# A change to a kernel

A Trainium2 kernel in Tile for eight cores. Each change is traced through the code before it is run; then its result is given, and at the end why.

## The inputs

From the reference program:

~~~python
D_MODEL = 2048
BATCH = 1
SEQ = 512
DEPTH = 1
GRID_W = 64
CTX_LEN = 256
HEAD_DIM = 128
A_Q_HEADS = 6
A_KV_HEADS = 2
B_Q_HEADS = 6
B_KV_HEADS = 2
CONV_CH = D_MODEL - (A_Q_HEADS + B_Q_HEADS) * HEAD_DIM
CONV_WIDTH = 3
WINDOW = 128
Q_BLOCK = 128
ROPE_BASE = 10000.0
ROPE_PAIRS = HEAD_DIM // 4
NORM_EPS = 1e-6
NEG_INF = -1e30
ATTN_SCALE = HEAD_DIM ** -0.5
FFN_HIDDEN = ((8 * D_MODEL + 3 * 256 - 1) // (3 * 256)) * 256
KV_W_A = A_KV_HEADS * HEAD_DIM
KV_W_B = B_KV_HEADS * HEAD_DIM
OFF_AK = 0
OFF_AV = OFF_AK + KV_W_A
OFF_BK = OFF_AV + KV_W_A
OFF_BV = OFF_BK + KV_W_B
KV_COLS = OFF_BV + KV_W_B
OFF_AQ = KV_COLS
OFF_BQ = OFF_AQ + A_Q_HEADS * HEAD_DIM
OFF_CONV = OFF_BQ + B_Q_HEADS * HEAD_DIM
IN_COLS = OFF_CONV + 3 * CONV_CH
N_MOD = 6
kernel_name = "hybrid_parallel_groups_dit_block"
_drawn_inputs = setup_float32
def setup_float32(seed: int = 0) -> dict:
    key = jax.random.key(0)
    ks = jax.random.split(key, 20)
    f32 = jnp.float32
    D, F, L = D_MODEL, FFN_HIDDEN, DEPTH
    def nrm(k, shape, scale):
        return jax.random.normal(k, shape, f32) * scale
    return {
        "x": nrm(ks[0], (BATCH, SEQ, D), 1.0),
        "c": nrm(ks[1], (BATCH, D), 1.0),
        "ctx": nrm(ks[2], (BATCH, CTX_LEN, D), 1.0),
        "c_ctx": nrm(ks[3], (D,), 1.0),
        "w_ada": nrm(ks[4], (L, D, N_MOD * D), D ** -0.5),
        "b_ada": nrm(ks[5], (L, N_MOD * D), 0.01),
        "g_mix_pre": 1.0 + nrm(ks[6], (L, D), 0.02),
        "g_mix_post": 1.0 + nrm(ks[7], (L, D), 0.02),
        "g_ffn_pre": 1.0 + nrm(ks[8], (L, D), 0.02),
        "g_ffn_post": 1.0 + nrm(ks[9], (L, D), 0.02),
        "w_in": nrm(ks[10], (L, D, IN_COLS), D ** -0.5),
        "q_norm": 1.0 + nrm(ks[11], (L, HEAD_DIM), 0.02),
        "k_norm": 1.0 + nrm(ks[12], (L, HEAD_DIM), 0.02),
        "sink": nrm(ks[13], (L, B_Q_HEADS), 1.0),
        "conv_w": nrm(ks[14], (L, CONV_WIDTH, CONV_CH), CONV_WIDTH ** -0.5),
        "w_out": nrm(ks[15], (L, D, D), D ** -0.5),
        "w_gate": nrm(ks[16], (L, D, F), D ** -0.5),
        "w_up": nrm(ks[17], (L, D, F), D ** -0.5),
        "w_down": nrm(ks[18], (L, F, D), F ** -0.5),
    }
def setup_float32(seed=0):
    import zlib
    import numpy as np
    out = dict(_drawn_inputs(seed))
    spreads = {}
    factors = {'b_ada': 3.278,
     'g_mix_pre': 3.392,
     'g_mix_post': 4.75,
     'g_ffn_pre': 4.723,
     'g_ffn_post': 58.927,
     'q_norm': 35.022,
     'k_norm': 102.883,
     'sink': 8.0}
    for name, (base, spread) in spreads.items():
        noise = np.random.default_rng([zlib.crc32(name.encode()), seed]).standard_normal(out[name].shape)
        drawn = base * np.exp(spread * noise) if base else spread * noise
        out[name] = __import__('jax').numpy.asarray(drawn.astype(out[name].dtype))
    for name, factor in factors.items():
        out[name] = (out[name] * factor).astype(out[name].dtype)
    return out
def setup_inputs():
    return {k: jnp.asarray(v).astype(jnp.bfloat16) for k, v in setup_float32(0).items()}
~~~

## The kernel

This version passes the check below.

~~~python
import numpy as np
import concourse.bass as bass
from concourse import mybir
F32, BF = mybir.dt.float32, mybir.dt.bfloat16
ACT = mybir.ActivationFunctionType
ALU = mybir.AluOpType
AX = mybir.AxisListType
C8 = ("core_a", "core_b", "hbm")
GROUPS = [list(range(8))]
EPS = 1e-6
SCALE = 128 ** -0.5
D = 2048
def input_shard_spec():
    return {
        "ctx": (None, "hbm", None),
        "g_mix_post": (None, C8),
        "g_ffn_pre": (None, C8),
        "g_ffn_post": (None, C8),
        "w_out": (None, None, C8),
        "w_gate": (None, None, ("core_a", "core_b")),
        "w_up": (None, None, ("core_a", "core_b")),
        "w_down": (None, None, C8),
    }
def rope_table():
    pos = np.arange(512)
    inv = np.power(np.float32(10000.0), -np.arange(32, dtype=np.float32) / np.float32(32)).astype(np.float32)
    ang = np.stack([pos // 64, pos % 64], axis=1).astype(np.float32)[:, :, None] * inv
    cos, sin = np.cos(ang), np.sin(ang)
    c = np.concatenate([cos, cos], axis=-1).reshape(512, 128)
    s = np.concatenate([-sin, sin], axis=-1).reshape(512, 128)
    both = np.stack([c, s], axis=1).reshape(2, 2, 128, 2, 128)
    return np.ascontiguousarray(both.transpose(0, 2, 1, 3, 4).reshape(256, 512)).astype(np.float32)
def mask_table(np_bf16):
    out = np.zeros((4, 128, 2, 2, 384), np.float32)
    i = np.arange(128)[:, None]
    for h in range(2):
        for qb in range(2):
            q = h * 256 + qb * 128 + i
            for hh in range(2):
                k = hh * 256 + np.arange(256)[None]
                out[2 + h, :, qb, hh, :256] = np.where(np.abs(q - k) <= 128, 0.0, -1e30)
    return out.reshape(512, 1536).astype(np_bf16)
def flag_table():
    out = np.zeros((8, 8), np.float32)
    for r in range(8):
        a = 1.0 if r < 4 else 0.0
        h = float(r & 1)
        out[r] = [a, 1.0 - a, h, 1.0 - h, a * -1e30, 0, 0, 0]
    return out
def kernel(tc, ins, outs):
    nc = tc.nc
    V, S, P, T = nc.vector, nc.scalar, nc.gpsimd, nc.tensor
    np_bf16 = mybir.dt.np(BF) if hasattr(mybir.dt, "np") else __import__("ml_dtypes").bfloat16
    rope_d = nc.inline_tensor(rope_table(), name="ropetab")
    mask_d = nc.inline_tensor(mask_table(np_bf16), name="masktab")
    flag_d = nc.inline_tensor(flag_table(), name="flagtab")
    ident_d = nc.inline_tensor(np.eye(128, dtype=np.float32), name="identtab")
    out = outs[0]
    pid = nc.partition_id()
    grp = pid // 2
    h = pid % 2
    typ = pid // 4
    class Group:
        def __init__(self, outs, n):
            self.cm = tc.collective(replica_groups=GROUPS, shared_outs=outs, sems=n)
            self.cc = self.cm.__enter__()
            self.i = 0
        def send(self, dst, src):
            f = " ".join("abcd"[: len(src.shape) - 1])
            sem = self.cc.sems[self.i]
            self.i += 1
            inc = self.cc.remote_dma_broadcast_einops(dst, src, remote_sem=sem, repeat=f"R p {f} -> S p R {f}")
            self.cc.wait_inc(sem, inc, acquire=[dst])
        def close(self):
            self.cm.__exit__(None, None, None)
    def opool(**k):
        cm = tc.sbuf_pool(bufs=1, **k)
        return cm, cm.__enter__()
    ms_cm = tc.manual_schedule()
    ms_cm.__enter__()
    p0_cm, p0 = opool(name="p0", side="left")
    a2_cm, a2 = opool(name="a2", side="left")
    a1_cm, a1 = opool(name="a1", side="right")
    ps_cm = tc.psum_pool(name="ps", bufs=1)
    ps = ps_cm.__enter__()
    def big(shape, dt=F32, name="big"):
        return ps.tile(shape, dt, tag="big", bufs=3, name=name)
    def acc(shape, dt=F32, name="acc"):
        return ps.tile(shape, dt, tag="acc", bufs=2, name=name)
    dma, adma = nc.sync.dma_start, nc.scalar.dma_start
    def gate(load, by):
        dep = mybir.DependencyInfo(mybir.DependencyClass.Sync, mybir.DependencyReason.DATA)
        tc.add_manual_dep(load.ins, by.ins.name, dep, reason="pace")
    modall = p0.tile([128, 8, 8], F32, name="modall")
    kvall = a2.tile([128, 8, 768], BF, name="kvall")
    sall = [p0.tile([128, 8, 8], F32, name=f"sall{q}") for q in range(2)]
    h2all = [p0.tile([128, 8, 512], BF, name=f"h2all{q}") for q in range(2)]
    g0 = Group([modall[:], kvall[:]], 2)
    row = lambda ap: ap.rearrange("(k p) -> k p", p=128)
    vr = p0.tile([32, 128], BF, name="vr")
    adma(out=vr[0:16], in_=row(ins["c"][0]))
    adma(out=vr[16:32], in_=row(ins["c_ctx"][:]))
    idf = p0.tile([128, 128], F32, name="idf")
    adma(out=idf[:], in_=ident_d[:])
    xt = [a1.tile([128, 2048], BF, tag="x", bufs=3, name=f"x{t}") for t in range(2)]
    def load_x(t):
        src = ins["ctx"][0] if t == 2 else ins["x"][0][bass.ds(h * 256 + t * 128, 128), :]
        for q in range(2):
            dma(out=xt[t][:, q * 1024 : q * 1024 + 1024], in_=src[:, q * 1024 : q * 1024 + 1024])
    load_x(0)
    adav = ins["w_ada"][0].rearrange("(k p) n -> p k n", p=128)
    def load_ada(c, step=4):
        t = a2.tile([128, 16, 256], BF, tag="ada", bufs=2, name=f"ada{c}")
        for k in range(0, 16, step):
            dma(out=t[:, k : k + step], in_=adav[:, k : k + step, bass.ds(pid * 256 + c * 2048, 256)])
        return t
    ada = {0: load_ada(0)}
    load_x(1)
    vr2 = p0.tile([53, 128], BF, name="vr2")
    bflat = ins["b_ada"][0].rearrange("(c n) -> c n", c=6)
    pd = nc.gpsimd.dma_start
    dma(out=vr2[0:16], in_=row(ins["g_mix_pre"][0]))
    for j in range(2):
        dma(out=vr2[32 + 6 * j : 38 + 6 * j], in_=bflat[:, bass.ds(pid * 256 + j * 128, 128)])
    dma(out=vr2[16:32], in_=ins["x"][0].rearrange("t (k p) -> t k p", p=128)[bass.ds(256 - h, 1), :, :].rearrange("o k p -> (o k) p"))
    for i, nm in enumerate(("g_mix_post", "g_ffn_pre", "g_ffn_post")):
        pd(out=vr2[44 + 2 * i : 46 + 2 * i], in_=row(ins[nm][0]))
    pd(out=vr2[50:53], in_=ins["conv_w"][0][:, bass.ds(grp * 128, 128)])
    ada[1] = load_ada(1)
    xt.append(a1.tile([128, 2048], BF, tag="x", bufs=3, name="x2"))
    load_x(2)
    nrm = a2.tile([128, 2, 128], BF, name="nrm")
    dma(out=nrm[:, 0, :], in_=ins["q_norm"][0].partition_broadcast(128))
    dma(out=nrm[:, 1, :], in_=ins["k_norm"][0].partition_broadcast(128))
    flg = p0.tile([128, 8], F32, name="flg")
    dma(out=flg[:], in_=flag_d[bass.ds(pid, 1), :].partition_broadcast(128).rearrange("p o f -> p (o f)"))
    FA, FB, FH, FL, NEGA = (flg[:, i : i + 1] for i in range(5))
    rope = a2.tile([128, 2, 2, 128], F32, name="rope")
    winv = ins["w_in"][0].rearrange("(k p) n -> p k n", p=128)
    wkv = a2.tile([128, 16, 256], BF, tag="w8", name="wkv")
    koff = typ * 512 + (grp % 2) * 128
    for k in range(0, 16, 4):
        for i in range(2):
            if (k, i) == (4, 0):
                dma(out=rope[:].rearrange("p a b c -> p (a b c)"), in_=rope_d[bass.ds(h * 128, 128), :])
            dma(out=wkv[:, k : k + 4, i * 128 : i * 128 + 128], in_=winv[:, k : k + 4, bass.ds(koff + 256 * i, 128)])
    snk = a2.tile([128, 3], BF, name="snk")
    dma(out=snk[:], in_=ins["sink"][:, bass.ds((grp % 2) * 3, 3)].partition_broadcast(128).rearrange("p o f -> p (o f)"))
    wq = a2.tile([128, 16, 384], BF, tag="w12", name="wq")
    for k in range(0, 16, 2):
        dma(out=wq[:, k : k + 2], in_=winv[:, k : k + 2, bass.ds(grp * 384 + 1024, 384)])
    xres = p0.tile([128, 2, 2, 256], BF, name="xres")
    for qb in range(2):
        for hh in range(2):
            r_ = hh * 256 + qb * 128
            dma(out=xres[:, qb, hh, :], in_=ins["x"][0][r_ : r_ + 128, bass.ds(pid * 256, 256)])
    msk = a2.tile([128, 2, 2, 384], BF, name="msk")
    dma(out=msk[:].rearrange("p a b c -> p (a b c)"), in_=mask_d[bass.ds((typ * 2 + h) * 128, 128), :])
    nhalf = p0.tile([128, 16], F32, name="nhalf")
    V.memset(nhalf[:], -0.5)
    ones = p0.tile([128, 128], F32, name="ones")
    V.memset(ones[:], 1.0)
    idb = p0.tile([128, 128], BF, name="idb")
    V.tensor_copy(idb[:], idf[:])
    def rsqrt_mean(dst, ssq, n, width):
        V.tensor_scalar(dst, ssq, 1.0 / n, EPS, op0=ALU.mult, op1=ALU.add)
        P.tensor_tensor(dst, dst, nhalf[:, 0:width], op=ALU.pow)
    vps = acc([128, 32], BF, name="vps")
    T.transpose(vps[:], vr[:], idb[0:32, 0:32])
    vt = p0.tile([128, 32], F32, name="vt")
    V.tensor_copy(vt[:], vps[:])
    th = p0.tile([128, 32], F32, name="th")
    S.activation(th[:], vt[:], ACT.Tanh, scale=0.5)
    V.scalar_tensor_tensor(th[:], th[:], 1.0, vt[:], op0=ALU.add, op1=ALU.mult)
    sc = p0.tile([128, 16, 2], BF, name="sc")
    V.tensor_scalar_mul(sc[:].rearrange("p k v -> p v k"), th[:].rearrange("p (v k) -> p v k", v=2), 0.5)
    xT = a1.tile([128, 16, 256], F32, name="xT")
    hT = a2.tile([128, 16, 386], BF, name="hT")
    junk = hT[:].rearrange("p a b -> p (a b)")[:, 0:2048]
    dhl = {}
    def x_ssq(t):
        ssq = a1.tile([128, 1], F32, name=f"ssq{t}")
        S.activation(junk, xt[t][:], ACT.Square, accum_out=ssq[:])
        dhl[t] = ssq
    def x_rstd(t):
        rs = a1.tile([128, 1], F32, name=f"rs{t}")
        rsqrt_mean(rs[:], dhl[t][:], D, 1)
        dhl[t] = rs
    def x_diag(t):
        rs = dhl[t]
        rh = a1.tile([128, 1], BF, name=f"rh{t}")
        V.tensor_copy(rh[:], rs[:])
        rl = a1.tile([128, 1], F32, name=f"rl{t}")
        V.tensor_sub(rl[:], rs[:], rh[:])
        dh = a1.tile([128, 128], BF, name=f"dh{t}")
        V.tensor_scalar_mul(dh[:], idf[:], rs[:])
        dl = a1.tile([128, 128], BF, name=f"dl{t}")
        V.tensor_scalar_mul(dl[:], idf[:], rl[:])
        dhl[t] = (dh, dl)
    def x_transpose(t):
        dh, dl = dhl[t]
        tps = []
        for half in range(2):
            tp = big([128, 8, 128], name="tp")
            for kk in range(8):
                k = half * 8 + kk
                T.matmul(tp[:, kk, :], lhsT=xt[t][:, k * 128 : (k + 1) * 128], rhs=dh[:], start=True, stop=False)
                T.matmul(tp[:, kk, :], lhsT=xt[t][:, k * 128 : (k + 1) * 128], rhs=dl[:], start=False, stop=True)
            tps.append(tp)
        return tps
    def x_copy(t, tps, on_act):
        for q in range(4):
            dst = xT[:, q * 4 : q * 4 + 4, t * 128 : (t + 1) * 128]
            src = tps[q // 2][:, (q % 2) * 4 : (q % 2) * 4 + 4, :]
            if q in on_act:
                S.copy(dst, src)
            else:
                V.tensor_copy(dst, src)
    mp = acc([128, 4, 2], name="mp")
    def mod_mm(ps_, i, c, j, v):
        for k in range(16):
            T.matmul(ps_[:, i, 0:v], lhsT=ada[c][:, k, j * 128 : (j + 1) * 128], rhs=sc[:, k, 0:v], start=(k == 0), stop=(k == 15))
    x_ssq(0)
    x_rstd(0)
    x_diag(0)
    mod_mm(mp, 0, 0, 0, 2)
    mod_mm(mp, 1, 0, 1, 2)
    tps0 = x_transpose(0)
    x_ssq(1)
    x_rstd(1)
    x_copy(0, tps0, (3,))
    x_diag(1)
    vps2 = acc([128, 53], BF, name="vps2")
    T.transpose(vps2[:], vr2[:], idb[0:53, 0:53])
    v2 = p0.tile([128, 53], F32, name="v2")
    V.tensor_copy(v2[:], vps2[:])
    gpre, xh = v2[:, 0:16], v2[:, 16:32]
    bad = v2[:, 32:44].rearrange("p (j c) -> p c j", j=2)
    mod_mm(mp, 2, 1, 0, 2)
    mod_mm(mp, 3, 1, 1, 2)
    mod = p0.tile([128, 2, 2, 2], F32, name="mod")
    for c in range(2):
        V.tensor_tensor(mod[:, c].rearrange("p v j -> p j v"), mp[:, 2 * c : 2 * c + 2, :], bad[:, c, :].unsqueeze(2).to_broadcast([128, 2, 2]), op=ALU.add)
    g0.send(modall[:], mod[:].rearrange("p a b c -> p (a b c)"))
    tps1 = x_transpose(1)
    x_ssq(2)
    x_copy(1, tps1, (3,))
    nw = a2.tile([128, 2, 128], F32, name="nw")
    P.tensor_scalar(nw[:], nrm[:], FA, FB, op0=ALU.mult, op1=ALU.add)
    cw = a2.tile([128, 2, 2, 128], F32, name="cw")
    sw = a2.tile([128, 2, 2, 128], F32, name="sw")
    def rope_table_of(w):
        for t in range(2):
            P.tensor_tensor(cw[:, w, t, :], rope[:, t, 0, :], nw[:, w, :], op=ALU.mult)
            for q in range(2):
                o4 = lambda ap, hf: ap.rearrange("p (a f e) -> p a f e", a=2, f=2)[:, :, hf, :]
                P.tensor_tensor(o4(sw[:, w, t, :], q), o4(rope[:, t, 1, :], q), o4(nw[:, w, :], 1 - q), op=ALU.mult)
    hj = a1.tile([128, 16], F32, name="hj")
    hs = a1.tile([128, 1], F32, name="hs")
    V.tensor_tensor_reduce(out=hj[:], in0=xh, in1=xh, scale=1.0, scalar=0.0, op0=ALU.mult, op1=ALU.add, accum_out=hs[:])
    x_rstd(2)
    s1 = p0.tile([128, 2, 16], F32, name="s1")
    for v in range(2):
        V.scalar_tensor_tensor(s1[:, v, :].rearrange("p (r j) -> p r j", j=2), modall[:, :, 4 + 2 * v : 6 + 2 * v], 1.0, gpre.rearrange("p (r j) -> p r j", j=2), op0=ALU.add, op1=ALU.mult)
    sh1 = lambda v, k: modall[:, k // 2, 2 * v + k % 2 : 2 * v + k % 2 + 1]
    def h_own(k):
        args = dict(scalar1=s1[:, 0, k : k + 1], scalar2=sh1(0, k), op0=ALU.mult, op1=ALU.add)
        if k in (2, 5, 8, 10, 13):
            S.activation(hT[:, k, 0:256], xT[:, k, 0:256], ACT.Identity, scale=s1[:, 0, k : k + 1], bias=sh1(0, k))
        elif k in (12, 14, 15):
            P.tensor_scalar(hT[:, k, 0:256], xT[:, k, 0:256], **args)
        else:
            V.tensor_scalar(hT[:, k, 0:256], xT[:, k, 0:256], **args)
    for k in range(3):
        h_own(k)
    x_diag(2)
    tps2 = x_transpose(2)
    for k in range(3, 16):
        h_own(k)
    for k in (0, 4, 1, 5, 2, 6, 3, 7, 8, 12, 9, 13, 10, 14, 11, 15):
        src = tps2[k // 8][:, k % 8, :]
        if k // 4 in (1, 3):
            S.activation(hT[:, k, 257:385], src, ACT.Identity, scale=s1[:, 1, k : k + 1], bias=sh1(1, k))
        else:
            V.tensor_scalar(hT[:, k, 257:385], src, s1[:, 1, k : k + 1], sh1(1, k), op0=ALU.mult, op1=ALU.add)
    rope_table_of(1)
    hps = acc([128, 1], name="hps")
    T.matmul(hps[:], lhsT=ones[:], rhs=hs[:], start=True, stop=True)
    hr = a1.tile([128, 1], F32, name="hr")
    rsqrt_mean(hr[:], hps[:], D, 1)
    xhn = a1.tile([128, 16], F32, name="xhn")
    V.scalar_tensor_tensor(xhn[:], xh, hr[:], s1[:, 0, :], op0=ALU.mult, op1=ALU.mult)
    V.tensor_tensor(hT[:, :, 256].rearrange("p (r j) -> p r j", j=2), xhn[:].rearrange("p (r j) -> p r j", j=2), modall[:, :, 0:2], op=ALU.add)
    a1_cm.__exit__(None, None, None)
    o_cm, op = opool(name="o", side="right", reuse_waits="tile")
    cols = [slice(0, 128), slice(128, 256), slice(257, 385)]
    def qk_post(psum, nh, w, t, dst):
        sq = op.tile([128, 128], BF, tag="sqj", bufs=1, name="sqj")
        ss = a2.tile([128, 3], F32, tag="qss", bufs=3, name="qss")
        for i in range(nh):
            S.activation(sq[:], psum[:, i, :], ACT.Square, accum_out=ss[:, i : i + 1])
        t1 = op.tile([128, 3, 128], F32, tag="t1", bufs=2, name="t1")
        rsqrt_mean(ss[:, 0:nh], ss[:, 0:nh], 128, nh)
        if t == 2:
            V.tensor_tensor(t1[:, 0:nh, :], psum, nw[:, w, :].unsqueeze(1).to_broadcast([128, nh, 128]), op=ALU.mult)
        else:
            t2 = op.tile([128, 3, 128], F32, tag="t2", bufs=1, name="t2")
            V.tensor_tensor(t1[:, 0:nh, :], psum, cw[:, w, t, :].unsqueeze(1).to_broadcast([128, nh, 128]), op=ALU.mult)
            f = lambda ap, hf: ap.rearrange("p n (a f e) -> p n a f e", a=2, f=2)[:, :, :, hf, :]
            for q in range(2):
                swv = sw[:, w, t, :].rearrange("p (a f e) -> p a f e", a=2, f=2)[:, :, q, :]
                if nh == 1:
                    V.tensor_tensor(f(t2[:, 0:1, :], q)[:, 0], f(psum, 1 - q)[:, 0], swv, op=ALU.mult)
                else:
                    V.tensor_tensor(f(t2[:, 0:nh, :], q), f(psum, 1 - q), swv.unsqueeze(1).to_broadcast([128, nh, 2, 32]), op=ALU.mult)
            V.tensor_tensor(t1[:, 0:nh, :], t1[:, 0:nh, :], t2[:, 0:nh, :], op=ALU.add)
        V.tensor_scalar(ss[:, 0:nh], ss[:, 0:nh], FA, FB, op0=ALU.mult, op1=ALU.add)
        for i in range(nh):
            S.activation(dst[:, i, :], t1[:, i, :], ACT.Copy, scale=ss[:, i : i + 1])
    kvm = a2.tile([128, 768], BF, name="kvm")
    kva = big([128, 2, 512], name="kva")
    kvc = acc([128, 256], name="kvc")
    for k in range(16):
        for t in range(3):
            T.matmul(kvc[:] if t == 2 else kva[:, t, 0:256], lhsT=hT[:, k, cols[t]], rhs=wkv[:, k, :], start=(k == 0), stop=(k == 15))
    sq = op.tile([128, 128], BF, tag="sqj", bufs=1, name="sqj")
    ss = a2.tile([128, 3], F32, tag="qss", bufs=3, name="qss")
    for t in range(3):
        S.activation(sq[:], kvc[:, 0:128] if t == 2 else kva[:, t, 0:128], ACT.Square, accum_out=ss[:, t : t + 1])
    t1 = op.tile([128, 3, 128], F32, tag="t1", bufs=2, name="t1")
    t2 = op.tile([128, 2, 128], F32, tag="t2", bufs=1, name="t2")
    V.tensor_tensor(t1[:, 0:2, :], kva[:, :, 0:128], cw[:, 1], op=ALU.mult)
    f4 = lambda ap, hf: ap.rearrange("p n (a f e) -> p n a f e", a=2, f=2)[:, :, :, hf, :]
    V.tensor_tensor(f4(t2[:], 0), f4(kva[:, :, 0:128], 1), f4(sw[:, 1], 0), op=ALU.mult)
    rsqrt_mean(ss[:], ss[:], 128, 3)
    V.tensor_tensor(f4(t2[:], 1), f4(kva[:, :, 0:128], 0), f4(sw[:, 1], 1), op=ALU.mult)
    V.tensor_tensor(t1[:, 2, :], kvc[:, 0:128], nw[:, 1, :], op=ALU.mult)
    V.tensor_tensor(t1[:, 0:2, :], t1[:, 0:2, :], t2[:], op=ALU.add)
    V.tensor_scalar(ss[:], ss[:], FA, FB, op0=ALU.mult, op1=ALU.add)
    S.copy(kvm[:, 384:640].rearrange("p (t n) -> p t n", t=2), kva[:, :, 128:256])
    S.copy(kvm[:, 640:768], kvc[:, 128:256])
    kn = a2.tile([128, 3, 128], BF, name="kn")
    for t in range(3):
        if t == 1:
            V.tensor_scalar_mul(kn[:, t, :], t1[:, t, :], ss[:, t : t + 1])
        else:
            S.activation(kn[:, t, :], t1[:, t, :], ACT.Copy, scale=ss[:, t : t + 1])
    def k_out():
        ktp = big([128, 3, 128], BF, name="ktp")
        for t in range(3):
            T.transpose(ktp[:, t, :], kn[:, t, :], idb[:])
        return V.tensor_copy(kvm[:, 0:384], ktp[:].rearrange("p a b -> p (a b)"))
    qT = a2.tile([128, 2, 3, 128], BF, name="qT")
    def q_mm(t, k0, k1, qp):
        for k in range(k0, k1):
            T.matmul(qp[:].rearrange("p a b -> p (a b)"), lhsT=hT[:, k, cols[t]], rhs=wq[:, k, :], start=(k == 0), stop=(k == 15))
    def q_post(t, qp):
        qn = a2.tile([128, 3, 128], BF, tag="qn", bufs=2, name="qn")
        qk_post(qp[:], 3, 0, t, qn)
        return qn
    def q_out(t, qn):
        qtp = big([128, 3, 128], BF, name="qtp")
        for i in range(3):
            T.transpose(qtp[:, i, :], qn[:, i, :], idb[:])
        V.tensor_copy(qT[:, t], qtp[:])
    qp0 = acc([128, 3, 128], name="qp")
    q_mm(0, 0, 8, qp0)
    kv_done = k_out()
    g0.send(kvall[:], kvm[:])
    g0.close()
    wc = op.tile([128, 3, 16, 128], BF, name="wc")
    for i in (2, 0, 1):
        for k in range(0, 16, 2):
            ld = dma(out=wc[:, i, k : k + 2], in_=winv[:, k : k + 2, bass.ds(grp * 128 + (2560 + 512 * i), 128)])
            if (i, k) == (0, 0):
                gate(ld, kv_done)
    ada[2] = load_ada(2, 2)
    wout = a2.tile([128, 16, 256], BF, tag="w8", name="wout")
    for k in range(0, 16, 2):
        dma(out=wout[:, k : k + 2], in_=ins["w_out"][0].rearrange("(k p) n -> p k n", p=128)[:, k : k + 2])
    ada[3] = load_ada(3, 2)
    ada[4] = load_ada(4, 2)
    wg = p0.tile([128, 16, 768], BF, name="wg")
    wu = p0.tile([128, 16, 768], BF, name="wu")
    def load_wgu(c0, n, src0, ks):
        lds = []
        for k in ks:
            for nm, t_ in (("w_gate", wg), ("w_up", wu)):
                lds.append(dma(out=t_[:, k : k + 2, c0 : c0 + n], in_=ins[nm][0].rearrange("(k p) n -> p k n", p=128)[:, k : k + 2, bass.ds(src0, n)]))
        return lds
    load_wgu(0, 256, h * 640, range(0, 16, 2))
    load_wgu(256, 384, h * 640 + 256, range(0, 8, 2))
    rope_table_of(0)
    q_mm(0, 8, 16, qp0)
    qn0 = q_post(0, qp0)
    qp1 = acc([128, 3, 128], name="qp")
    q_mm(1, 0, 16, qp1)
    q_out(0, qn0)
    qn1 = q_post(1, qp1)
    sinkraw = a2.tile([128, 3], F32, name="sinkraw")
    P.tensor_scalar_mul(sinkraw[:], snk[:], 1.0 / SCALE)
    P.tensor_scalar(sinkraw[:], sinkraw[:], FB, NEGA, op0=ALU.mult, op1=ALU.add)
    evo = [op.tile([128, 8, 512], BF, name=f"evo{q}") for q in range(2)]
    g1 = Group([t[:] for t in (*evo, *sall, *h2all)], 6)
    st = [p0.tile([128, 2, 4], F32, name=f"st{q}") for q in range(2)]
    jk = [p0.tile([128, 256], BF, name=f"jk{i}") for i in range(2)]
    om = [op.tile([128, 4, 128], BF, name=f"om{qb}") for qb in range(2)]
    val = op.tile([128, 257], F32, name="val")
    zz = op.tile([128, 258], F32, name="zz")
    cy = op.tile([128, 256], F32, name="cy")
    def conv(i):
        cp = acc([128, 257], name=f"cp{i}")
        for k in range(16):
            T.matmul(cp[:], lhsT=wc[:, i, k, :], rhs=hT[:, k, 0:257], start=(k == 0), stop=(k == 15))
        return cp
    def conv_post(i, cp):
        if i == 2:
            S.copy(val[:], cp[:])
        elif i == 0:
            V.tensor_tensor(zz[:, 1:257], cp[:, 0:256], val[:, 0:256], op=ALU.mult)
            V.scalar_tensor_tensor(zz[:, 0:1], cp[:, 256:257], FH, val[:, 256:257], op0=ALU.mult, op1=ALU.mult)
            V.scalar_tensor_tensor(zz[:, 257:258], cp[:, 256:257], FL, val[:, 256:257], op0=ALU.mult, op1=ALU.mult)
            S.activation(cy[:], zz[:, 0:256], ACT.Copy, scale=v2[:, 50:51])
            V.scalar_tensor_tensor(cy[:], zz[:, 1:257], v2[:, 51:52], cy[:], op0=ALU.mult, op1=ALU.add)
            V.scalar_tensor_tensor(cy[:], zz[:, 2:258], v2[:, 52:53], cy[:], op0=ALU.mult, op1=ALU.add)
        else:
            for qb in range(2):
                V.tensor_tensor(om[qb][:, 3, :], cp[:, qb * 128 : (qb + 1) * 128], cy[:, qb * 128 : (qb + 1) * 128], op=ALU.mult)
    cpv = conv(2)
    q_out(1, qn1)
    conv_post(2, cpv)
    for qb in range(2):
        for hh in range(2):
            S.activation(jk[0][:], xres[:, qb, hh, :], ACT.Square, accum_out=st[qb][:, hh, 3:4])
    kvp = a2.tile([128, 2, 768], BF, name="kvp")
    V.tensor_copy(kvp[:, :, 0:384], kvall[:, bass.ds(grp * 2, 2), 0:384])
    S.copy(kvp[:, :, 384:768], kvall[:, bass.ds(grp * 2, 2), 384:768])
    md = p0.tile([128, 4, 2], F32, name="md")
    U = [dict() for _ in range(6)]
    at = a2.tile([128, 3072], F32, tag="w12", name="at")
    pts = [op.tile([128, 6, 3, 128], BF, tag="pt", bufs=2, name="pt") for _ in range(2)]
    def at_s(u):
        qb, i = divmod(u, 3)
        sp = big([128, 2, 512], name="sp")
        for hh in range(2):
            T.matmul(sp[:, hh, 0:384], lhsT=qT[:, qb, i, :], rhs=kvp[:, hh, 0:384], start=True, stop=True)
        U[u]["sp"] = sp
    def at_max(u):
        qb, i = divmod(u, 3)
        e = u % 2
        sm = at[:, e * 768 : e * 768 + 768]
        mx = a2.tile([128, 1], F32, tag="mx", bufs=3, name="mx")
        V.tensor_tensor_reduce(out=sm.rearrange("p (a b) -> p a b", a=2), in0=U[u]["sp"][:, :, 0:384], in1=msk[:, qb], scale=1.0, scalar=sinkraw[:, i : i + 1], op0=ALU.add, op1=ALU.max, accum_out=mx[:])
        ng = a2.tile([128, 1], F32, tag="ng", bufs=3, name="ng")
        V.tensor_scalar_mul(ng[:], mx[:], -SCALE)
        pr = at[:, 1536 + e * 384 : 1920 + e * 384].bitcast(BF)
        ls = a2.tile([128, 1], F32, tag="ls", bufs=3, name="ls")
        S.activation(pr, sm, ACT.Exp, scale=SCALE, bias=ng[:], accum_out=ls[:])
        es = a2.tile([128, 1], F32, tag="es", bufs=3, name="es")
        S.activation(es[:], sinkraw[:, i : i + 1], ACT.Exp, scale=SCALE, bias=ng[:])
        U[u].update(pr=pr, ls=ls, es=es)
    def at_norm(u):
        ls, pr = U[u]["ls"], U[u]["pr"]
        V.tensor_add(ls[:], ls[:], U[u]["es"][:])
        V.reciprocal(ls[:], ls[:])
        dg = op.tile([128, 128], BF, tag="dgs", bufs=2, name="dgs")
        V.tensor_scalar_mul(dg[:], idf[:], ls[:])
        pp = big([128, 6, 128], name="pp")
        for kt in range(6):
            T.matmul(pp[:, kt, :], lhsT=pr[:, kt * 128 : kt * 128 + 128], rhs=dg[:], start=True, stop=True)
        U[u]["pp"] = pp
    def at_copy(u):
        qb, i = divmod(u, 3)
        V.tensor_copy(pts[qb][:, 0:4, i, :], U[u]["pp"][:, 0:4, :])
        S.copy(pts[qb][:, 4:6, i, :], U[u]["pp"][:, 4:6, :])
    def at_pv(qb, cpp=None):
        o_ = acc([128, 3, 128], name="o_")
        for kt in range(6):
            hh, j = kt // 3, kt % 3
            T.matmul(o_[:].rearrange("p a b -> p (a b)"), lhsT=kvp[:, hh, 384 + j * 128 : 512 + j * 128], rhs=pts[qb][:, kt].rearrange("p a b -> p (a b)"), start=(kt == 0), stop=(kt == 5))
        V.tensor_copy(om[qb][:, 0:3, :], o_[:])
        if cpp is not None:
            conv_post(1, cpp)
        g1.send(evo[qb][:], om[qb][:].rearrange("p a b -> p (a b)"))
    def row_bcast(c, name):
        gp = acc([128, 256], name="gp")
        for j in range(2):
            dg = p0.tile([128, 128], F32, tag="dg", bufs=2, name="dg")
            V.tensor_scalar_mul(dg[:], idf[:], md[:, c, j : j + 1])
            T.matmul(gp[:, j * 128 : (j + 1) * 128], lhsT=ones[:], rhs=dg[:], start=True, stop=True)
        g_ = p0.tile([128, 256], F32, name=name)
        S.copy(g_[:], gp[:])
        return g_
    at_s(0)
    at_s(1)
    cpg = conv(0)
    at_s(2)
    at_max(0)
    at_max(1)
    at_norm(0)
    conv_post(0, cpg)
    at_max(2)
    at_s(3)
    at_norm(1)
    at_copy(0)
    at_max(3)
    at_s(4)
    at_norm(2)
    cpp = conv(1)
    at_copy(1)
    at_max(4)
    at_s(5)
    at_copy(2)
    at_pv(0, cpp)
    at_norm(3)
    mp2 = acc([128, 2, 2], name="mp2")
    at_max(5)
    at_norm(4)
    at_copy(3)
    mod_mm(mp2, 0, 2, 0, 1)
    mod_mm(mp2, 1, 2, 1, 1)
    at_norm(5)
    at_copy(4)
    at_copy(5)
    at_pv(1)
    V.tensor_tensor(md[:, 0, :], mp2[:, :, 0], bad[:, 2, :], op=ALU.add)
    V.tensor_tensor(md[:, 0, :], md[:, 0, :], v2[:, 44:46], op=ALU.mult)
    gtb0 = row_bcast(0, "gtb0")
    NB = {}
    us = [[p0.tile([128, 256], F32, name=f"u{q}{hh}") for hh in range(2)] for q in range(2)]
    def op_mm(qb):
        ys = []
        for hh in range(2):
            y = acc([128, 256], name="y")
            n = 0
            for g in range(4):
                for j in range(4):
                    kt = 3 * g + j if j < 3 else 12 + g
                    T.matmul(y[:], lhsT=evo[qb][:, 2 * g + hh, j * 128 : (j + 1) * 128], rhs=wout[:, kt, :], start=(n == 0), stop=(n == 15))
                    n += 1
            ys.append(y)
        return ys
    def op_post(qb, ys):
        for hh in range(2):
            y = ys[hh]
            u = us[qb][hh]
            S.activation(jk[0][:], y[:], ACT.Square, accum_out=st[qb][:, hh, 0:1])
            V.tensor_tensor(u[:], y[:], gtb0[:], op=ALU.mult)
            V.tensor_tensor_reduce(out=jk[1][:], in0=xres[:, qb, hh, :], in1=u[:], scale=1.0, scalar=0.0, op0=ALU.mult, op1=ALU.add, accum_out=st[qb][:, hh, 1:2])
            S.activation(jk[0][:], u[:], ACT.Square, accum_out=st[qb][:, hh, 2:3])
        g1.send(sall[qb][:], st[qb][:].rearrange("p a b -> p (a b)"))
    h2m = [p0.tile([128, 2, 256], BF, name=f"h2m{q}") for q in range(2)]
    def norm2(qb):
        sr = p0.tile([128, 2, 4], F32, name=f"sr{qb}")
        V.tensor_reduce(out=sr[:].rearrange("p a b -> p (a b)"), in_=sall[qb][:].rearrange("p r s -> p s r"), axis=AX.X, op=ALU.add)
        r1 = p0.tile([128, 2], F32, name=f"r1{qb}")
        rsqrt_mean(r1[:], sr[:, :, 0], D, 2)
        r2 = p0.tile([128, 2], F32, name=f"r2{qb}")
        V.tensor_tensor(r2[:], sr[:, :, 2], r1[:], op=ALU.mult)
        V.scalar_tensor_tensor(r2[:], sr[:, :, 1], 2.0, r2[:], op0=ALU.mult, op1=ALU.add)
        V.tensor_tensor(r2[:], r2[:], r1[:], op=ALU.mult)
        V.tensor_tensor(r2[:], r2[:], sr[:, :, 3], op=ALU.add)
        rsqrt_mean(r2[:], r2[:], D, 2)
        xn = []
        for hh in range(2):
            u = us[qb][hh]
            V.scalar_tensor_tensor(u[:], u[:], r1[:, hh : hh + 1], xres[:, qb, hh, :], op0=ALU.mult, op1=ALU.add)
        for hh in range(2):
            u = us[qb][hh]
            x2n = p0.tile([128, 256], BF, tag="x2n", bufs=2, name="x2n")
            S.activation(x2n[:], u[:], ACT.Copy, scale=r2[:, hh : hh + 1])
            xn.append(x2n)
        return xn
    def h2_out(qb, xn):
        for hh in range(2):
            tp = big([128, 2, 128], BF, name="tp2")
            for j in range(2):
                T.transpose(tp[:, j, :], xn[hh][:, j * 128 : (j + 1) * 128], idb[:])
                last = V.tensor_scalar(h2m[qb][:, j, hh * 128 : (hh + 1) * 128], tp[:, j, :], md[:, 2, j : j + 1], md[:, 1, j : j + 1], op0=ALU.mult, op1=ALU.add)
        g1.send(h2all[qb][:], h2m[qb][:].rearrange("p a b -> p (a b)"))
        return last
    op_post(0, op_mm(0))
    mp3 = big([128, 4, 2], name="mp3")
    for c in (3, 4):
        for j in range(2):
            mod_mm(mp3, 2 * (c - 3) + j, c, j, 1)
    V.tensor_tensor(md[:, 1:3, :], mp3[:, :, 0].rearrange("p (c j) -> p c j", j=2), bad[:, 3:5, :], op=ALU.add)
    V.scalar_tensor_tensor(md[:, 2, :], md[:, 2, :], 1.0, v2[:, 46:48], op0=ALU.add, op1=ALU.mult)
    ys1 = op_mm(1)
    xn0 = norm2(0)
    h2_done = h2_out(0, xn0)
    gate(load_wgu(256, 384, h * 640 + 256, range(8, 16, 2))[0], h2_done)
    op_post(1, ys1)
    xn1 = norm2(1)
    o_cm.__exit__(None, None, None)
    a2_cm.__exit__(None, None, None)
    q_cm, q1 = opool(name="q1", side="right", reuse_waits="tile")
    b_cm, b = opool(name="b", side="left", reuse_waits="tile")
    ada[5] = q1.tile([128, 16, 256], BF, name="ada5")
    for k in range(0, 16, 4):
        dma(out=ada[5][:, k : k + 4], in_=adav[:, k : k + 4, bass.ds(pid * 256 + 5 * 2048, 256)])
    for k in range(0, 16, 4):
        for nm, t_ in (("w_gate", wg), ("w_up", wu)):
            dma(out=t_[:, k : k + 4, 640:768], in_=ins[nm][0].rearrange("(k p) n -> p k n", p=128)[:, k : k + 4, 1280:1408])
    wd = b.tile([128, 44, 256], BF, name="wd")
    wdv = ins["w_down"][0].rearrange("(k p) n -> p k n", p=128)
    for i in range(0, 44, 4):
        dma(out=wd[:, i : i + 4, :], in_=wdv[:, i : i + 4, :])
    hall = [b.tile([128, 8, 1408], BF, name=f"hall{q}") for q in range(2)]
    fall = [b.tile([128, 8, 256], BF, name=f"fall{i}") for i in range(4)]
    yall = [b.tile([128, 8, 1], F32, name=f"yall{i}") for i in range(4)]
    hm = [q1.tile([128, 1408], BF, name=f"hm{qb}") for qb in range(2)]
    hsel = q1.tile([128, 8, 2, 128], BF, name="hsel")
    def gu_tile(qb, m):
        ha = h2all[qb][:].rearrange("p r (j t) -> p r j t", j=2)
        n = 256 if m < 5 else 128
        gu = big([128, 2, 512], name="gu")
        for i, w_ in enumerate((wg, wu)):
            for k in range(16):
                rhs = ha[:, k // 2, k % 2, :] if m < 5 else hsel[:, k // 2, k % 2, :]
                T.matmul(gu[:, i, 0:n], lhsT=w_[:, k, m * 128 : (m + 1) * 128], rhs=rhs, start=(k == 0), stop=(k == 15))
        sg = q1.tile([128, 256], F32, tag="sg", bufs=2, name="sg")
        S.activation(sg[:, 0:n], gu[:, 0, 0:n], ACT.Silu)
        V.tensor_tensor(hm[qb][:, m * 256 : m * 256 + n], gu[:, 1, 0:n], sg[:, 0:n], op=ALU.mult)
    def select(qb):
        P.tensor_copy(hsel[:].rearrange("p r j t -> p (r j) t"), h2all[qb][:].rearrange("p r (j t) -> p (r j) t", j=2)[:, :, bass.ds(h * 128, 128)])
    gu_tile(0, 0)
    h2_out(1, xn1)
    g1.close()
    g2 = Group([t[:] for t in (*hall, *fall, *yall)], 10)
    select(0)
    for m in range(1, 6):
        gu_tile(0, m)
        if m == 3:
            mp4 = acc([128, 2, 2], name="mp4")
            mod_mm(mp4, 0, 5, 0, 1)
            mod_mm(mp4, 1, 5, 1, 1)
            V.tensor_tensor(md[:, 3, :], mp4[:, :, 0], bad[:, 5, :], op=ALU.add)
            V.tensor_tensor(md[:, 3, :], md[:, 3, :], v2[:, 48:50], op=ALU.mult)
        if m == 4:
            gtb1 = row_bcast(3, "gtb1")
    g2.send(hall[0][:], hm[0][:])
    select(1)
    for m in range(6):
        gu_tile(1, m)
    g2.send(hall[1][:], hm[1][:])
    for qb in range(2):
        for hh in range(2):
            i = 2 * qb + hh
            y = acc([128, 256], name="yd")
            n = 0
            for r in range(8):
                for m in range(5):
                    kt = (r // 2) * 11 + (r % 2) * 5 + m
                    T.matmul(y[:], lhsT=hall[qb][:, r, m * 256 + hh * 128 : m * 256 + hh * 128 + 128], rhs=wd[:, kt, :], start=(n == 0), stop=False)
                    n += 1
            for q in range(4):
                n += 1
                T.matmul(y[:], lhsT=hall[qb][:, 2 * q + hh, 1280:1408], rhs=wd[:, q * 11 + 10, :], start=False, stop=(n == 44))
            ym = b.tile([128, 1], F32, tag="ym", bufs=2, name="ym")
            S.activation(jk[0][:], y[:], ACT.Square, accum_out=ym[:])
            g2.send(yall[i][:], ym[:])
            yg = b.tile([128, 256], F32, tag="yg", bufs=2, name="yg")
            V.tensor_tensor(yg[:], y[:], gtb1[:], op=ALU.mult)
            s4 = b.tile([128, 1], F32, tag="s4", bufs=2, name="s4")
            V.tensor_reduce(out=s4[:], in_=yall[i][:, :, 0], axis=AX.X, op=ALU.add)
            rsqrt_mean(s4[:], s4[:], D, 1)
            fm = b.tile([128, 256], BF, tag="fm", bufs=2, name="fm")
            V.scalar_tensor_tensor(fm[:], yg[:], s4[:], us[qb][hh][:], op0=ALU.mult, op1=ALU.add)
            g2.send(fall[i][:], fm[:])
            r_ = hh * 256 + qb * 128
            dma(out=out[0, r_ : r_ + 128, :], in_=fall[i][:].rearrange("p r n -> p (r n)"))
    g2.close()
    ms_cm.__exit__(None, None, None)
    for cm in (b_cm, q_cm, p0_cm, ps_cm):
        cm.__exit__(None, None, None)
~~~

## The check

Each version is built for the chip and then run in the instruction-level simulator with its race detector on. The run must end, and the outputs must be finite and agree with the reference within bounds. A version can fail by a data race, a semaphore race, a deadlock, NaN or inf, wrong values, a read of memory that it has not written, or a refusal by the build. The simulator fills memory that was never written with NaN and refuses most reads of bytes that still belong to an earlier tile. Tile gives a tile its slot at its first write; tiles of one tag take their slots in the order in which the code first writes them, while other ready work may be reordered; a deadlock over slots is found when the kernel is built.

## Change 1, to the kernel above

~~~diff
--- before.py
+++ after.py
@@ -84,13 +84,19 @@
     ps_cm = tc.psum_pool(name="ps", bufs=1)
     ps = ps_cm.__enter__()
     def big(shape, dt=F32, name="big"):
-        return ps.tile(shape, dt, tag="big", bufs=3, name=name)
+        return ps.tile(shape, dt, tag="big", bufs=2, name=name)
     def acc(shape, dt=F32, name="acc"):
-        return ps.tile(shape, dt, tag="acc", bufs=2, name=name)
+        return ps.tile(shape, dt, tag="acc", bufs=4, name=name)
     dma, adma = nc.sync.dma_start, nc.scalar.dma_start
     def gate(load, by):
         dep = mybir.DependencyInfo(mybir.DependencyClass.Sync, mybir.DependencyReason.DATA)
         tc.add_manual_dep(load.ins, by.ins.name, dep, reason="pace")
+    wrm = p0.tile([128, 512], BF, name="wrm")
+    P.memset(wrm[:], 0.0)
+    def warm(n):
+        w_ = acc([128, 512], name="warm")
+        for _ in range(n):
+            T.matmul(w_[:], lhsT=wrm[:, 0:128], rhs=wrm[:], start=True, stop=True)
     modall = p0.tile([128, 8, 8], F32, name="modall")
     kvall = a2.tile([128, 8, 768], BF, name="kvall")
     sall = [p0.tile([128, 8, 8], F32, name=f"sall{q}") for q in range(2)]
@@ -165,6 +171,7 @@
     def rsqrt_mean(dst, ssq, n, width):
         V.tensor_scalar(dst, ssq, 1.0 / n, EPS, op0=ALU.mult, op1=ALU.add)
         P.tensor_tensor(dst, dst, nhalf[:, 0:width], op=ALU.pow)
+    warm(8)
     vps = acc([128, 32], BF, name="vps")
     T.transpose(vps[:], vr[:], idb[0:32, 0:32])
     vt = p0.tile([128, 32], F32, name="vt")
@@ -200,10 +207,10 @@
     def x_transpose(t):
         dh, dl = dhl[t]
         tps = []
-        for half in range(2):
-            tp = big([128, 8, 128], name="tp")
-            for kk in range(8):
-                k = half * 8 + kk
+        for q in range(4):
+            tp = acc([128, 4, 128], name="tp")
+            for kk in range(4):
+                k = q * 4 + kk
                 T.matmul(tp[:, kk, :], lhsT=xt[t][:, k * 128 : (k + 1) * 128], rhs=dh[:], start=True, stop=False)
                 T.matmul(tp[:, kk, :], lhsT=xt[t][:, k * 128 : (k + 1) * 128], rhs=dl[:], start=False, stop=True)
             tps.append(tp)
@@ -211,24 +218,26 @@
     def x_copy(t, tps, on_act):
         for q in range(4):
             dst = xT[:, q * 4 : q * 4 + 4, t * 128 : (t + 1) * 128]
-            src = tps[q // 2][:, (q % 2) * 4 : (q % 2) * 4 + 4, :]
+            src = tps[q][:]
             if q in on_act:
                 S.copy(dst, src)
             else:
                 V.tensor_copy(dst, src)
-    mp = acc([128, 4, 2], name="mp")
-    def mod_mm(ps_, i, c, j, v):
+    mp = big([128, 4, 2], name="mp")
+    def mod_mm(ps_, i, c, j, v, pad=False):
         for k in range(16):
+            if pad and k % 4 == 0:
+                warm(2)
             T.matmul(ps_[:, i, 0:v], lhsT=ada[c][:, k, j * 128 : (j + 1) * 128], rhs=sc[:, k, 0:v], start=(k == 0), stop=(k == 15))
     x_ssq(0)
     x_rstd(0)
     x_diag(0)
-    mod_mm(mp, 0, 0, 0, 2)
+    mod_mm(mp, 0, 0, 0, 2, True)
     mod_mm(mp, 1, 0, 1, 2)
     tps0 = x_transpose(0)
     x_ssq(1)
     x_rstd(1)
-    x_copy(0, tps0, (3,))
+    x_copy(0, tps0, (1, 3))
     x_diag(1)
     vps2 = acc([128, 53], BF, name="vps2")
     T.transpose(vps2[:], vr2[:], idb[0:53, 0:53])
@@ -236,7 +245,7 @@
     V.tensor_copy(v2[:], vps2[:])
     gpre, xh = v2[:, 0:16], v2[:, 16:32]
     bad = v2[:, 32:44].rearrange("p (j c) -> p c j", j=2)
-    mod_mm(mp, 2, 1, 0, 2)
+    mod_mm(mp, 2, 1, 0, 2, True)
     mod_mm(mp, 3, 1, 1, 2)
     mod = p0.tile([128, 2, 2, 2], F32, name="mod")
     for c in range(2):
@@ -273,12 +282,13 @@
             V.tensor_scalar(hT[:, k, 0:256], xT[:, k, 0:256], **args)
     for k in range(3):
         h_own(k)
+    warm(8)
     x_diag(2)
     tps2 = x_transpose(2)
     for k in range(3, 16):
         h_own(k)
     for k in (0, 4, 1, 5, 2, 6, 3, 7, 8, 12, 9, 13, 10, 14, 11, 15):
-        src = tps2[k // 8][:, k % 8, :]
+        src = tps2[k // 4][:, k % 4, :]
         if k // 4 in (1, 3):
             S.activation(hT[:, k, 257:385], src, ACT.Identity, scale=s1[:, 1, k : k + 1], bias=sh1(1, k))
         else:
@@ -319,10 +329,10 @@
             S.activation(dst[:, i, :], t1[:, i, :], ACT.Copy, scale=ss[:, i : i + 1])
     kvm = a2.tile([128, 768], BF, name="kvm")
     kva = big([128, 2, 512], name="kva")
-    kvc = acc([128, 256], name="kvc")
+    kvc = big([128, 2, 512], name="kvc")[:, 0, 0:256]
     for k in range(16):
         for t in range(3):
-            T.matmul(kvc[:] if t == 2 else kva[:, t, 0:256], lhsT=hT[:, k, cols[t]], rhs=wkv[:, k, :], start=(k == 0), stop=(k == 15))
+            T.matmul(kvc if t == 2 else kva[:, t, 0:256], lhsT=hT[:, k, cols[t]], rhs=wkv[:, k, :], start=(k == 0), stop=(k == 15))
     sq = op.tile([128, 128], BF, tag="sqj", bufs=1, name="sqj")
     ss = a2.tile([128, 3], F32, tag="qss", bufs=3, name="qss")
     for t in range(3):
@@ -346,7 +356,7 @@
         else:
             S.activation(kn[:, t, :], t1[:, t, :], ACT.Copy, scale=ss[:, t : t + 1])
     def k_out():
-        ktp = big([128, 3, 128], BF, name="ktp")
+        ktp = acc([128, 3, 128], BF, name="ktp")
         for t in range(3):
             T.transpose(ktp[:, t, :], kn[:, t, :], idb[:])
         return V.tensor_copy(kvm[:, 0:384], ktp[:].rearrange("p a b -> p (a b)"))
@@ -359,7 +369,7 @@
         qk_post(qp[:], 3, 0, t, qn)
         return qn
     def q_out(t, qn):
-        qtp = big([128, 3, 128], BF, name="qtp")
+        qtp = acc([128, 3, 128], BF, name="qtp")
         for i in range(3):
             T.transpose(qtp[:, i, :], qn[:, i, :], idb[:])
         V.tensor_copy(qT[:, t], qtp[:])
@@ -437,7 +447,9 @@
     S.copy(kvp[:, :, 384:768], kvall[:, bass.ds(grp * 2, 2), 384:768])
     md = p0.tile([128, 4, 2], F32, name="md")
     U = [dict() for _ in range(6)]
-    at = a2.tile([128, 3072], F32, tag="w12", name="at")
+    at = a2.tile([128, 3077], F32, tag="w12", name="at")
+    for i in range(3):
+        P.tensor_copy(at[:, i * 769 + 768 : i * 769 + 769], sinkraw[:, i : i + 1])
     pts = [op.tile([128, 6, 3, 128], BF, tag="pt", bufs=2, name="pt") for _ in range(2)]
     def at_s(u):
         qb, i = divmod(u, 3)
@@ -447,40 +459,45 @@
         U[u]["sp"] = sp
     def at_max(u):
         qb, i = divmod(u, 3)
-        e = u % 2
-        sm = at[:, e * 768 : e * 768 + 768]
+        sm = at[:, i * 769 : i * 769 + 768]
         mx = a2.tile([128, 1], F32, tag="mx", bufs=3, name="mx")
         V.tensor_tensor_reduce(out=sm.rearrange("p (a b) -> p a b", a=2), in0=U[u]["sp"][:, :, 0:384], in1=msk[:, qb], scale=1.0, scalar=sinkraw[:, i : i + 1], op0=ALU.add, op1=ALU.max, accum_out=mx[:])
         ng = a2.tile([128, 1], F32, tag="ng", bufs=3, name="ng")
         V.tensor_scalar_mul(ng[:], mx[:], -SCALE)
-        pr = at[:, 1536 + e * 384 : 1920 + e * 384].bitcast(BF)
+        U[u]["ng"] = ng
+    def at_exp(u):
+        i = u % 3
+        o = 2307 + (u % 2) * 385
+        pr = at[:, o : o + 385].bitcast(BF)
         ls = a2.tile([128, 1], F32, tag="ls", bufs=3, name="ls")
-        S.activation(pr, sm, ACT.Exp, scale=SCALE, bias=ng[:], accum_out=ls[:])
-        es = a2.tile([128, 1], F32, tag="es", bufs=3, name="es")
-        S.activation(es[:], sinkraw[:, i : i + 1], ACT.Exp, scale=SCALE, bias=ng[:])
-        U[u].update(pr=pr, ls=ls, es=es)
+        S.activation(pr[:, 0:769], at[:, i * 769 : i * 769 + 769], ACT.Exp, scale=SCALE, bias=U[u]["ng"][:], accum_out=ls[:])
+        U[u].update(pr=pr, ls=ls)
     def at_norm(u):
-        ls, pr = U[u]["ls"], U[u]["pr"]
-        V.tensor_add(ls[:], ls[:], U[u]["es"][:])
+        ls = U[u]["ls"]
         V.reciprocal(ls[:], ls[:])
         dg = op.tile([128, 128], BF, tag="dgs", bufs=2, name="dgs")
-        V.tensor_scalar_mul(dg[:], idf[:], ls[:])
-        pp = big([128, 6, 128], name="pp")
+        S.activation(dg[:], idf[:], ACT.Copy, scale=ls[:])
+        U[u]["dg"] = dg
+    def at_t(u):
+        pr, dg = U[u]["pr"], U[u]["dg"]
+        pa = acc([128, 4, 128], name="pa")
+        pb = acc([128, 2, 128], name="pb")
         for kt in range(6):
-            T.matmul(pp[:, kt, :], lhsT=pr[:, kt * 128 : kt * 128 + 128], rhs=dg[:], start=True, stop=True)
-        U[u]["pp"] = pp
+            dst = pa[:, kt, :] if kt < 4 else pb[:, kt - 4, :]
+            T.matmul(dst, lhsT=pr[:, kt * 128 : kt * 128 + 128], rhs=dg[:], start=True, stop=True)
+        U[u].update(pa=pa, pb=pb)
     def at_copy(u):
         qb, i = divmod(u, 3)
-        V.tensor_copy(pts[qb][:, 0:4, i, :], U[u]["pp"][:, 0:4, :])
-        S.copy(pts[qb][:, 4:6, i, :], U[u]["pp"][:, 4:6, :])
-    def at_pv(qb, cpp=None):
+        V.tensor_copy(pts[qb][:, 0:4, i, :], U[u]["pa"][:])
+        S.copy(pts[qb][:, 4:6, i, :], U[u]["pb"][:])
+    def at_pv(qb):
         o_ = acc([128, 3, 128], name="o_")
         for kt in range(6):
             hh, j = kt // 3, kt % 3
             T.matmul(o_[:].rearrange("p a b -> p (a b)"), lhsT=kvp[:, hh, 384 + j * 128 : 512 + j * 128], rhs=pts[qb][:, kt].rearrange("p a b -> p (a b)"), start=(kt == 0), stop=(kt == 5))
+        return o_
+    def at_send(qb, o_):
         V.tensor_copy(om[qb][:, 0:3, :], o_[:])
-        if cpp is not None:
-            conv_post(1, cpp)
         g1.send(evo[qb][:], om[qb][:].rearrange("p a b -> p (a b)"))
     def row_bcast(c, name):
         gp = acc([128, 256], name="gp")
@@ -493,39 +510,40 @@
         return g_
     at_s(0)
     at_s(1)
-    cpg = conv(0)
-    at_s(2)
     at_max(0)
-    at_max(1)
-    at_norm(0)
-    conv_post(0, cpg)
-    at_max(2)
-    at_s(3)
-    at_norm(1)
-    at_copy(0)
-    at_max(3)
-    at_s(4)
-    at_norm(2)
-    cpp = conv(1)
-    at_copy(1)
-    at_max(4)
-    at_s(5)
-    at_copy(2)
-    at_pv(0, cpp)
-    at_norm(3)
-    mp2 = acc([128, 2, 2], name="mp2")
-    at_max(5)
-    at_norm(4)
-    at_copy(3)
-    mod_mm(mp2, 0, 2, 0, 1)
-    mod_mm(mp2, 1, 2, 1, 1)
-    at_norm(5)
-    at_copy(4)
+    at_exp(0)
+    for u in range(6):
+        if u == 0:
+            cpg = conv(0)
+        if u == 1:
+            conv_post(0, cpg)
+            cpp = conv(1)
+        if u == 2:
+            conv_post(1, cpp)
+            mp2 = acc([128, 2, 2], name="mp2")
+            mod_mm(mp2, 0, 2, 0, 1)
+            mod_mm(mp2, 1, 2, 1, 1)
+            V.tensor_tensor(md[:, 0, :], mp2[:, :, 0], bad[:, 2, :], op=ALU.add)
+            V.tensor_tensor(md[:, 0, :], md[:, 0, :], v2[:, 44:46], op=ALU.mult)
+        if u < 4:
+            at_s(u + 2)
+        if u == 3:
+            at_copy(2)
+            o0 = at_pv(0)
+        if u < 5:
+            at_max(u + 1)
+        at_norm(u)
+        if u < 5:
+            at_exp(u + 1)
+        at_t(u)
+        if u in (1, 2, 4, 5):
+            at_copy(u - 1)
+        if u == 3:
+            at_send(0, o0)
+        if u == 4:
+            gtb0 = row_bcast(0, "gtb0")
     at_copy(5)
-    at_pv(1)
-    V.tensor_tensor(md[:, 0, :], mp2[:, :, 0], bad[:, 2, :], op=ALU.add)
-    V.tensor_tensor(md[:, 0, :], md[:, 0, :], v2[:, 44:46], op=ALU.mult)
-    gtb0 = row_bcast(0, "gtb0")
+    at_send(1, at_pv(1))
     NB = {}
     us = [[p0.tile([128, 256], F32, name=f"u{q}{hh}") for hh in range(2)] for q in range(2)]
     def op_mm(qb):
@@ -573,12 +591,13 @@
         return xn
     def h2_out(qb, xn):
         for hh in range(2):
-            tp = big([128, 2, 128], BF, name="tp2")
+            tp = acc([128, 2, 128], BF, name="tp2")
             for j in range(2):
                 T.transpose(tp[:, j, :], xn[hh][:, j * 128 : (j + 1) * 128], idb[:])
                 last = V.tensor_scalar(h2m[qb][:, j, hh * 128 : (hh + 1) * 128], tp[:, j, :], md[:, 2, j : j + 1], md[:, 1, j : j + 1], op0=ALU.mult, op1=ALU.add)
         g1.send(h2all[qb][:], h2m[qb][:].rearrange("p a b -> p (a b)"))
         return last
+    warm(3)
     op_post(0, op_mm(0))
     mp3 = big([128, 4, 2], name="mp3")
     for c in (3, 4):
@@ -624,6 +643,7 @@
         V.tensor_tensor(hm[qb][:, m * 256 : m * 256 + n], gu[:, 1, 0:n], sg[:, 0:n], op=ALU.mult)
     def select(qb):
         P.tensor_copy(hsel[:].rearrange("p r j t -> p (r j) t"), h2all[qb][:].rearrange("p r (j t) -> p (r j) t", j=2)[:, :, bass.ds(h * 128, 128)])
+    warm(12)
     gu_tile(0, 0)
     h2_out(1, xn1)
     g1.close()
~~~

### Trace

1. The hunks in order.
 - `big` goes from 3 to 2 buffers and `acc` from 2 to 4; new SBUF tile `wrm` [128,512] BF in `p0`; new `warm(n)` using an `acc` tile.
 - `warm(8)` before `vps`.
 - `x_transpose` and `x_copy`: four one-bank `acc` tiles in place of two `big` tiles.
 - `mp` moves to `big`; `mod_mm` gets `pad`; S takes copies 1 and 3.
 - `warm(8)` before `x_diag(2)`; `tps2[k // 4][:, k % 4, :]`.
 - `kvc` becomes a slice of a `big` tile; `ktp`, `qtp`, `tp2` move to `acc`.
 - `at` grows from 3072 to 3077 columns, with a sink column after each of three score rows. The tag `es` goes; `at_exp`, `at_t`, `at_send` are split out; `pa`, `pb` replace `pp`.
 - The attention loop is reordered; `mp2` and `gtb0` move earlier. `warm(3)` and `warm(12)` are added.

2. PSUM total. A `big` tile of [128,2,512] F32 is 4096 bytes, two banks. 2 × 2 + 4 × 1 = 8 banks, exactly the eight that the Trainium skill gives (PSUM). `tp` [128,4,128] F32 is 2048 bytes, one bank; `pa` likewise; `o_` and `cp` are smaller. Closed.

3. `warm`. Is `wrm` written before it is read? `P.memset(wrm[:], 0.0)` covers all 512 columns, and T waits on it. The operands are SBUF [128,128] and [128,512], and the output is 512 fp32, one bank. Nobody reads the tile, so it frees after its own matmuls. Do the pad matmuls break the open group in `mp`? They write another bank, and `first_mm` clears bits only in the output's own bank (the Trainium skill, PSUM), so `mp` keeps accumulating. Closed.

4. `x_transpose`. Four `tp` tiles are live; q covers k = 4q..4q+3. First trip k = 0..3, last k = 12..15. `x_copy` reads `tps[q][:]` into `xT[:, q*4 : q*4+4]`: same mapping. `tps2[15 // 4][:, 3, :]` is tile 3, slot 3. `vps2` comes after the copies of `tps0`, the padded `warm` tiles free alone, and `hps` comes after all reads of `tps2`. Each slot wait is met by V or S work that does not wait on later T work. Closed.

5. `kvc`. `big([128, 2, 512])[:, 0, 0:256]` is one bank of the second `big` slot; `mp` was read into `mod` before. `kvc[:, 0:128]` and `kvc[:, 128:256]` slice it as before. The scores `sp0`, `sp1` take the slots of `kva`, `kvc` after `t1`, `t2`, `ss` and `kvm` are formed. Closed.

6. `at` layout. Score rows are 0..767, 769..1536, 1538..2305; sink columns 768, 1537, 2306. The probabilities start at 2307 and 2692, each 385 words, ending at 3077: inside. `pr[:, 0:769]` is written and lhsT reads only 0..767, so the unwritten element 769 is never read. The sink columns are written by `P.tensor_copy(at[:, i * 769 + 768 ...], sinkraw)`, and `at_max` never overwrites them. `accum_out` now sums 769 terms, which equals the former `ls + es`; the accumulator adds fp32 results. The values close.
 The first write of `at` waits for the release of `wq` (tag `w12`), whose last reader `q_mm(1, 0, 16, qp1)` stands earlier and needs no later P work. Closed.

7. Attention slots. u=0: `cpg`, `pa0`, `pb0` are live. u=1: `conv_post(0, cpg)` frees one, `cpp` takes one, `pa1` takes the fourth, and `pb1` is a fifth. Does that deadlock? `at_copy(0)` comes after `at_t(1)` in the code but depends only on `pa0`, `pb0`. V reaches it through `at_max(2)` and the reciprocal of u=1, S through `dg(1)` and `at_exp(2)`; none needs `pb1`. T waits there and is released. A wait on a release coded later already exists: `load_ada(4, 2)` takes the slot of `ada[2]`, read later by `mod_mm(mp2, ...)`. Under the stated slot rule, with ready work allowed to go ahead, there is no cycle.
 u=2: `mp2` is read by V before `pb2` needs its slot. u=3: `o0`, `pa3`, `pb3`. u=4: `pa3`, `pb3`, `pa4`, `pb4`, four exactly. u=5: `gp` was freed by `S.copy`. Scores: `at_s(u + 2)` reuses the slot read by `at_max(u)`, already issued. Copies: 0, 1, 2, 3, 4, 5 once each, with `at_copy(2)` before `at_pv(0)` and `conv_post(1, cpp)` at u=2 before `at_send(0, o0)` at u=3. Closed.

8. Engine rules. `P.tensor_copy` and `P.memset` touch SBUF only. `pa` is read by V and `pb` by S, in separate tiles and so separate banks. `S.activation(dg[:], idf[:], ACT.Copy, scale=ls[:])` has a [128,1] pointer scale in SBUF. `ng` (3 buffers) and `dgs` (2) are reused only after their readers. Closed.

9. SBUF space. Pools `p0` and `a2` (left) and `o` (right) are open together, so is the sum near the limit? Bytes per partition, each slot padded to 32.
 - `p0`: modall 256, sall 512, h2all 16384, vr 256, idf 512, vr2 256, flg 32, xres 2048, nhalf 64, ones 512, idb 256, vt and th 256, sc 64, v2 224, mod 32, s1 128, wg and wu 49152, st 64, jk 1024, md 32, dg 1024, gtb0 and gtb1 2048, us 4096, h2m 2048, sr 64, r1 and r2 128, x2n 1024: 82496. With `wrm` 1024: 83520.
 - `a2`: kvall 12288, ada 16384, nrm 512, rope 2048, w8 8192, snk 32, w12 12320 (12308 padded), msk 3072, hT 12352, nw 1024, cw and sw 4096, qss 96, kvm 1536, kn 768, qT 1536, qn 1536, sinkraw 32, kvp 3072, mx, ng and ls 288: 81184. Before it was 81248, with `es` 96 and w12 12288.
 - `o`: sqj 256, t1 3072, t2 1536, wc 12288, evo 16384, om 2048, val 1056, zz 1056, cy 1024, pt 9216, dgs 512: 48448.

 Before: 82496 + 81248 + 48448 = 212192. After: 83520 + 81184 + 48448 = 213152.

10. The limit. The Trainium skill (SBUF) gives 224 KiB active less 16 KiB of descriptor scratch, about 208 KiB, which is 212992 bytes. The earlier version fits with 800 bytes to spare; the changed one is 160 bytes over. The growth is `wrm` at 1024 and `w12` at 32, against 96 saved by `es`. Without padding of the narrow tiles the sum is roughly 530 bytes lower and would fit, so the finding rests on the 32-byte padding and the round limit. The later phase (`p0` + `b` + `q1`) is far below.

11. Weighing. Data flow, PSUM slots and the folded sink all close. The tightest slot, `pb1`, is released by `at_copy(0)`. The one fault met is space: three pools open together come to 213152 bytes against 212992, which the build would refuse before any run. The margin is narrow, so a pass stays quite possible; the forecast is a refusal for lack of space.

Verdict before the run: the build refuses it (chance of passing: 45 in 100).

### Result

The version was refused by the build.

~~~text
ValueError: Not enough space for pool "o" with 47.3125 kb per partition, max_allocated=0 in MemoryType.SB. There was 47 kb per partition left
Pool allocated at kernel.py:96
~~~

## Trying a fix

Steps 9 and 10 found it: pool "o" asks 47.3125 kb, the 48448 bytes summed there. The message leaves 47 kb, 48128 bytes, so 320 are missing. The 1024-byte `wrm` set it off; halving its width frees 512 and doubled repeats keep the warming.

~~~diff
--- before.py
+++ after.py
@@ -92,9 +92,9 @@
         dep = mybir.DependencyInfo(mybir.DependencyClass.Sync, mybir.DependencyReason.DATA)
         tc.add_manual_dep(load.ins, by.ins.name, dep, reason="pace")
-    wrm = p0.tile([128, 512], BF, name="wrm")
+    wrm = p0.tile([128, 256], BF, name="wrm")
     P.memset(wrm[:], 0.0)
     def warm(n):
-        w_ = acc([128, 512], name="warm")
-        for _ in range(n):
+        w_ = acc([128, 256], name="warm")
+        for _ in range(2 * n):
             T.matmul(w_[:], lhsT=wrm[:, 0:128], rhs=wrm[:], start=True, stop=True)
     modall = p0.tile([128, 8, 8], F32, name="modall")
~~~

With `wrm` at 512 bytes, 47.5 kb should remain for the 47.3125 kb of pool "o", a margin of 192 bytes. Each warm matmul stays inside one bank with matching 256-column operand and output, and the columns streamed stay equal. PSUM remains eight banks. The remaining risk is a fault that the refusal hid, chiefly the `acc` slots around `pb1` or the folded sink; the order of releases read from the code shows no cycle. Chance of passing: 77 in 100.

The patched version passed the check.

The patched version builds and passes, so pool "o" now fits and no second fault showed; it was not run on a chip. The 192-byte margin is counted, as the result prints no space. This cures the fault. It gives up the full width of each warming matmul, and `range(2 * n)` issues twice as many. Narrowing `wrm` to its first 128 columns and repeating four times would free 256 bytes more.

## Why change 1 failed

Pools that are open together share one partition's space, so a pool fits only in what the others leave. The Trainium skill (SBUF) gives that space as about 208 KiB; the build's own count decides.

Before the change the same count left 640 bytes beyond what `o` needs. The change added a net 960 to `p0` and `a2`: 1024 for `wrm` and 32 for `at`, less the 96 of `es`.

On a chip. The build refuses this version, so no program exists and nothing reaches a chip.

The trace in hindsight. Steps 9 and 10 decided it: the pool totals 83520, 81184 and 48448 recount correctly, and the last equals the request in the message to the byte, which bears out the 32-byte padding that step 10 left open.

Step 10 is false in two figures: "160 bytes over", where the message gives 320; and "800 bytes to spare", which by the same count is 640. Both came from taking "about 208 KiB" as exactly 212992. Step 11 repeats "213152 bytes against 212992"; the message implies 212832, and the printed lines do not explain the difference of 160.

The doubts over `pb1`, the folded sink column and the PSUM total are settled for the check by the patched version, which keeps those lines.

To carry over. When a change adds even a 1 KiB tile to a long-lived pool, sum in padded bytes every pool open at the same time, and treat a remainder of a few hundred bytes under the 208 KiB figure as undecided, since that figure is approximate.
